# Two-layer hybrid-attention transformer with RoPE, RMS norms and squared-ReLU MLP

A Trainium2 kernel in raw Bass, and a series of changes to it. Each change is traced through the code, then its result is given.

The kernel keeps the activations `x` in SBUF and runs two layers, each with an input projection, attention over two sets of heads, an output projection and an MLP, and then a final norm. Weights stream into a four-slot ring `raw`; they are split into a high part `w_hi` and a low part `w_lo`, and the tensor engine forms each product with them from high-high, high-low and low-high matmuls into PSUM. At the start the tensor engine runs warm-up matmuls, transposes the gain rows into `banks[7]` and transposes the tiles of `x` into `banks[4:8]`, from which the scalar and vector engines build the two halves of `xt`. Each engine has its own instruction stream, and explicit semaphores order them: loads raise counts such as `tile_loaded` and `raw_ready`, copies raise `tile_hi` and `hi_done`, subtractions raise `split_done`, and transposes raise `turned`.

## The inputs

The reference program's inputs, by name, type and shape:

~~~text
x: float32 [1, 256, 1024]
attn_norm: float32 [2, 1024]
w_in: float32 [2, 1024, 3072]
moba_out_norm: float32 [2, 512]
dil_out_norm: float32 [2, 512]
w_out: float32 [2, 1024, 1024]
mlp_norm: float32 [2, 1024]
w_up: float32 [2, 1024, 4096]
w_down: float32 [2, 4096, 1024]
final_norm: float32 [1024]
~~~

## The kernel

This version passes the check below. Parts that the changes do not touch are left out, as marked.

~~~python
import math
import numpy as np
import concourse.bass as bass
from concourse import mybir
from contextlib import ExitStack
F32 = mybir.dt.float32
F32R = mybir.dt.float32r
BF16 = mybir.dt.bfloat16
ALU = mybir.AluOpType
ACT = mybir.ActivationFunctionType
P = 128
D_MODEL = 1024
SEQ = 256
DEPTH = 2
HEAD_DIM = 64
HALF = HEAD_DIM // 2
N_HEADS = D_MODEL // HEAD_DIM
SET_HEADS = N_HEADS // 2
D_SET = SET_HEADS * HEAD_DIM
D_FF = 4 * D_MODEL
SCALE = HEAD_DIM ** -0.5
DILATED_CONFIGS = ((128, 1), (512, 4), (2048, 16))
ROPE_THETA = 10000.0
NORM_EPS = 1e-6
NEG_INF = -1e30
TOK = SEQ // P
KT = D_MODEL // P
BANK = 512
CHUNK = 2048
UNIT = CHUNK // 2
RING = 4
UNITS_HELD = 2 * RING
GROUPS = 3 * D_MODEL // BANK
IN_CHUNKS = 2 * GROUPS
OUT_CHUNKS = D_MODEL * D_MODEL // (P * CHUNK)
ATT_UNITS = 2 * (IN_CHUNKS + OUT_CHUNKS)
UPS = D_FF // BANK * 2
CHUNKS = IN_CHUNKS + OUT_CHUNKS + 2 * UPS
UNITS = 2 * CHUNKS
FIRST_UP = IN_CHUNKS + OUT_CHUNKS
WARM_UP = 8
HI_AHEAD = 6
LO_AHEAD = 4
VISITS = CHUNKS // RING
MLP_TURNS = (UPS - 2) // 2
SPLIT_TURNS = MLP_TURNS - 1
GROUP_COLUMNS = [3, 4, 5, 0, 1, 2]
ROPE_GROUPS = {0: 0, 1: 1, 3: 2, 4: 3}
V_GROUPS = {2: 0, 5: 1}
QK_STEPS = [19, 21, 23, 25, 29, 31, 33, 35, 43, 44, 45, 46, 48, 49, 50, 51]
QK_AT = {s: h for h, s in enumerate(QK_STEPS)}
NORM_AT = {s + 1: h for s, h in QK_AT.items()}
TURN_GROUP = 4
TURN_GROUPS = 3 * N_HEADS // TURN_GROUP
TURN_RING = 3 * 4 // TURN_GROUP
PT_AT = {s + 3 + h // 12: h - h // 4 - 1 for s, h in QK_AT.items() if h % 4}
PV_AT = {29: (0, 1), 42: (2, 3), 50: (4, 5), 56: (6, 7)}
QUADS_AT = {19: 0, 29: 4, 42: 8, 48: 12}
SQUARES_LATE = {30: (0, 1), 43: (2, 3), 51: (4, 5), 57: (6, 7)}
LAST_PAIR = {p: pairs[-1] for pairs in PV_AT.values() for p in pairs}
CROSS_AT = [{36: ((4, 0),), 40: ((4, 1),)},
            {8: ((0, 0), (0, 1)), 13: ((1, 0),), 16: ((1, 1),), 36: ((4, 0),), 40: ((4, 1),)}]
SUM_AT = [{36: (4, 0), 40: (4, 1)},
          {8: (0, 0), 9: (0, 1), 14: (1, 0), 16: (1, 1), 36: (4, 0), 40: (4, 1)}]
APART = {(l, *half): n for n, (l, half) in enumerate((l, half) for l in range(DEPTH) for half in SUM_AT[l].values())}
ROPE_ROW = 9
ROPE_AT = {10: (0, 0), 14: (1, 0), 15: (0, 1), 18: (1, 1), 28: (3, 0), 32: (3, 1), 37: (4, 0), 41: (4, 1)}
ROPE_ORDER = {half: n for n, half in enumerate(ROPE_AT.values())}
V_AT = {8 * g + 4 * t + 4: (g, t) for g in V_GROUPS for t in range(TOK)}
TAIL = 56
STAT_D = 47
X_AT = {TAIL + n: n for n in range(2 * TOK)}
PAIRS = N_HEADS // 2
SET_PAIRS = PAIRS // 2
SET_ADDS = SET_PAIRS - 1
HI_LATE = {28: 3, 30: 2}
HI_AT = {s + HI_LATE.get(s, int(s % 8 in (0, 4))): s // 2 + HI_AHEAD for s in range(0, 2 * ATT_UNITS, 2)}
TR_X, TR_M, TRS = 0, KT, 2 * KT
ST_X, ST_D, ST_A, ST_M, STATS = 0, 1, 2, 3, 4
def hybrid_kernel(nc, x_d, w_in, w_out, w_up, w_down, final_g, gain_rows_d, ident_d, masks_d, rope_d,
                  out_d):
    ctx = ExitStack()
    with ctx:
        def sb(name, shape, dt=F32):
            return ctx.enter_context(nc.sbuf_tensor(name, [P, *shape], dt))
        def sem(name):
            return ctx.enter_context(nc.semaphore(name))
# ... lines 88 to 119 left out
        gain_rows = ctx.enter_context(nc.sbuf_tensor("gain_rows", [n_gains, P], F32))
# ... lines 121 to 130 left out
        psum = ctx.enter_context(nc.psum_tensor("psum", [P, 8, BANK], F32))
# ... lines 132 to 135 left out
        stat = o_bank[:, 0:TOK]
        x_banks, m_banks = banks[4:8], banks[0:4]
        up_banks = [psum[:, 4:6, :], psum[:, 6:8, :]]
        x_loaded = [sem(f"x_loaded{n}") for n in range(3)]
        masks_loaded = sem("masks_loaded")
        gains_loaded = sem("gains_loaded")
        rope_loaded = sem("rope_loaded")
        final_gain_loaded = sem("final_gain_loaded")
        powers_set = sem("powers_set")
        ones_set = sem("ones_set")
        gains_turned = sem("gains_turned")
        gains_kept = sem("gains_kept")
        raw_ready = [sem(f"raw_ready{n}") for n in range(RING)]
        tile_loaded = [sem(f"tile_loaded{n}") for n in range(3)]
        tiles_loaded = sem("tiles_loaded")
        tile_hi = sem("tile_hi")
        tile_split = sem("tile_split")
        ident_made = sem("ident_made")
        first_lo_half = sem("first_lo_half")
        first_ready = [sem(f"first_ready{n}") for n in range(2)]
        first_hi = sem("first_hi")
        hi_done = sem("hi_done")
        split_done = sem("split_done")
        weights_used = sem("weights_used")
        half_done = sem("half_done")
        x_updated = sem("x_updated")
        x_mid = sem("x_mid")
        x_d_added = sem("x_d_added")
        turned = sem("turned")
# ... lines 165 to 207 left out
        def used(l, u):
            return l * UNITS + u + (1 + UNITS_HELD)
        def group_bank(g, t):
            return banks[3 * t]
        def qk_banks(g, hg):
            first = 2 * hg + 4 * int(g == 1)
            return psum[:, first:first + 2, :]
        def qk_half(l, g, hg):
            return l * 8 + ROPE_ORDER[g, hg]
        def as_loaded(part):
            return part.rearrange("p (n i c) -> p n i c", i=2, c=HALF)
        def halves_apart(unit):
            return unit.rearrange("p (i n c) -> p n i c", i=2, c=HALF)
        def tile_apart(w, k):
            part = slice(k // 2 % 2 * UNIT, (k // 2 % 2 + 1) * UNIT)
            return halves_apart(w[:, k // 4, part])[:, k % 2 * SET_HEADS:(k % 2 + 1) * SET_HEADS, :, :]
        def turns_heads(c):
            return isinstance(c, int) and c < IN_CHUNKS and c // 2 in ROPE_GROUPS
        def turn_blocks(j):
            first = j % TURN_RING * TURN_GROUP
            return range(first, first + TURN_GROUP)
        def last_head(j):
            return (TURN_GROUP * (j + 1) - 1) // 3
        def turned_through(h):
            return (3 * h + 2) // TURN_GROUP + 1
        def buffer_left(l, g, hg):
            return max(qk_half(l_, *half) + 1 for l_ in range(l + 1) for half in ROPE_ORDER
                       if half[1] == hg and qk_half(l_, *half) < qk_half(l, g, hg))
        def score_bank(h):
            return banks[(1, 2, 4, 5)[h % 4]]
        def half_group(l, g):
            return l * (GROUPS - 1) + g
        def turned_tile(x_or_m, k):
            return x_or_m[k % 4][:, k // 4 * SEQ:(k // 4 + 1) * SEQ]
        def o_tile(p):
            return o_bank[:, p % 2 * SEQ:(p % 2 + 1) * SEQ]
        def o_gain(p):
            column = p + (2 * KT + SET_PAIRS if p < SET_PAIRS else 2 * KT - SET_PAIRS)
            return gains[:, column:column + 1]
        def visit(l, c):
            return l * (16 * VISITS) + 16 * (c // RING + 1)
        def wait_all(eng, constant, *others):
            values = [eng.compute_val(value) for _, value in others]
            eng.wait_ge(*constant)
            for (other, _), value in zip(others, values):
                eng.wait_ge(other, value)
        @block.sync
        def _(sp):
            sp.dma_start(x[:, :, 0:SEQ], x_v[:, :, 0:SEQ]).then_inc(x_loaded[0], 16)
            sp.dma_start(x[:, :, SEQ:BANK], x_v[:, :, SEQ:BANK]).then_inc(x_loaded[1], 16)
            def load(l, c, slot, src, k, after_first=False):
                pool_too = [(first_lo_half, l)] if after_first and l > 0 else []
                wait_all(sp, (split_done, UNITS_HELD), (split_done, l * UNITS + c * 2 + 2), *pool_too)
                sp.dma_start(raw[:, slot, :].rearrange("p (k n) -> p k n", k=k), src)\
                    .then_inc(raw_ready[slot], 16)
            def at(view, l):
                return view[bass.ds(l, 1)].rearrange("a p k n -> p (a k) n")
            for l in range(DEPTH):
                cols = slice(GROUP_COLUMNS[0] * BANK, (GROUP_COLUMNS[0] + 1) * BANK)
                if l == 0:
                    for k in range(2, 4):
                        part = slice(k * BANK, (k + 1) * BANK)
                        sp.dma_start(raw[:, 0, part].rearrange("p (k n) -> p k n", k=1),
                                     at(in_v[:, :, k:k + 1, cols], l)).then_inc((tile_loaded[2], raw_ready[0])[k - 2], 16)
                    sp.dma_start(x[:, :, BANK:D_MODEL], x_v[:, :, BANK:D_MODEL]).then_inc(x_loaded[2], 16)
                    for half in range(2):
                        k = 4 + 2 * half
                        sp.dma_start(raw[:, 1, half * UNIT:(half + 1) * UNIT].rearrange("p (k n) -> p k n", k=2),
                                     at(in_v[:, :, k:k + 2, cols], l))\
                            .then_inc((tiles_loaded, raw_ready[1])[half], 16)
                else:
                    wait_all(sp, (split_done, UNITS_HELD), (split_done, l * UNITS + 2))
                    sp.dma_start(raw[:, 0, 0:BANK].rearrange("p (k n) -> p k n", k=1),
                                 at(in_v[:, :, 0:1, cols], l)).then_inc(first_ready[0], 16)
                    sp.dma_start(raw[:, 0, BANK:UNIT].rearrange("p (k n) -> p k n", k=1),
                                 at(in_v[:, :, 1:2, cols], l)).then_inc(first_ready[1], 16)
                    sp.dma_start(raw[:, 0, UNIT:CHUNK].rearrange("p (k n) -> p k n", k=2),
                                 at(in_v[:, :, 2:4, cols], l)).then_inc(raw_ready[0], 16)
                for c in range(2 if l == 0 else 1, IN_CHUNKS):
                    cols = GROUP_COLUMNS[c // 2] * BANK
                    load(l, c, c % RING, at(in_v[:, :, 4 * (c % 2):4 * (c % 2) + 4, cols:cols + BANK], l), 4,
                         after_first=c == RING)
                    if l == 0 and c == RING - 1:
                        sp.dma_start(rope_tab[:, :, :], rope_d).then_inc(rope_loaded, 16)
                        sp.dma_start(masks[:, :, :], masks_d).then_inc(masks_loaded, 16)
                for n in range(OUT_CHUNKS):
                    c = IN_CHUNKS + n
                    k = 2 * ((n + 2) % OUT_CHUNKS)
                    load(l, c, c % RING, at(out_v[:, :, k:k + 2, :], l), 2)
                def load_up(l, c, i, slot):
                    src = up_v[bass.ds(l, 1), :, :, bass.ds(i * SEQ, SEQ)]
                    load(l, c, slot, src.rearrange("a p k n -> p (a k) n"), KT)
                def load_down(l, c, i, slot):
                    src = down_v[bass.ds(l, 1), :, bass.ds(i * 2, 2), :]
                    load(l, c, slot, src.rearrange("a p k n -> p (a k) n"), 2)
                load_up(l, FIRST_UP, 0, FIRST_UP % RING)
                with sp.Fori(0, MLP_TURNS) as j:
                    c = j * 4 + (FIRST_UP + 1)
                    load_up(l, c, j * 2 + 1, 1)
# ... lines 307 to 311 left out
                load_down(l, CHUNKS - 1, UPS - 1, 3)
            sp.dma_start(final_gain[:, :], final_g.rearrange("(a n) -> a n", a=1).broadcast_to([P, D_MODEL]))\
                .then_inc(final_gain_loaded, 16)
            def store(t, n):
                cols = slice(n * BANK, (n + 1) * BANK)
                sp.dma_start(out_d[0][t * P:(t + 1) * P, cols], x[:, t, cols]).then_inc(out_written, 16)
            sp.wait_ge(final_by_act, 1)
            store(0, 1)
            sp.wait_ge(final_by_dve, 1)
            store(0, 0)
            sp.wait_ge(final_by_dve, 2)
            store(1, 0)
            sp.wait_ge(out_written, 16 * 4)
        @block.gpsimd
        def _(pool):
            pool.memset(ones[:, :], 1.0).then_inc(powers_set, 1)
            pool.memset(powers[:, 0, :], -0.5).then_inc(powers_set, 1)
            pool.memset(powers[:, 1, :], -1.0).then_inc(powers_set, 1)
            pool.wait_ge(powers_set, 3)
            pool.affine_select(ident[:, :], ones[:, :].broadcast_to([P, P]), [[-1, P]], ALU.is_equal, 0.0,
                               base=0, channel_multiplier=1).then_inc(ident_made, 1)
            def inverse_rms(l, n, width=D_MODEL):
                if n in (ST_X, ST_M):
                    wait_all(pool, (powers_set, 3), (summed, l * 2 + int(n == ST_M) + 2))
                    pool.tensor_scalar(means[:, n, :], sums[:, n, :], 1.0 / width, NORM_EPS,
                                       ALU.mult, ALU.add).then_inc(mean_done, 1)
                pool.wait_ge(mean_done, l * STATS + n + 1)
                pool.tensor_tensor(rstd[:, n, :], means[:, n, :], powers[:, int(n == ST_M), :],
                                   ALU.pow).then_inc(rstd_done, 1)
            def rope_sum(l, g, hg):
                j, n = ROPE_GROUPS[g], qk_half(l, g, hg)
                pool.wait_ge(rope_terms, n + 1)
                if l > 0 or j > 1:
                    pool.wait_ge(scored, l * N_HEADS + (4 * hg + 4 if j > 1 else 4 * hg + 4 - SET_HEADS))
                dst = (q_t, k_t)[j % 2][:, hg, :, :]
                a, b = (r[:, n % 2, :].rearrange("p (i t) -> p i t", i=2) for r in (rope_a, rope_b))
                pool.tensor_tensor(dst[:, 0, :], a[:, 0, :], b[:, 1, :], ALU.subtract)
                pool.tensor_tensor(dst[:, 1, :], a[:, 1, :], b[:, 0, :], ALU.add).then_inc(rope_done, 1)
            def add_squares(l, p):
                st, n = divmod(p, SET_PAIRS)
                pool.wait_ge(o_squared, l * PAIRS + p + 1)
                before = (l * 2 + st) * SET_ADDS + n - 1
                if before > 0:
                    pool.wait_ge(o_sums_added, before)
                if n == 1 and before > 0:
                    pool.wait_ge(o_summed, l * 2 + st)
                pool.tensor_tensor(o_sum[:, :], o_sq[:, 0, :] if n == 1 else o_sum[:, :], o_sq[:, n % 2, :],
                                   ALU.add).then_inc(o_sums_added, 1)
            for l in range(DEPTH):
                if l > 0:
                    pool.wait_ge(hi_done, l * UNITS + 1)
                    pool.tensor_tensor(tile_apart(w_lo, 1), as_loaded(raw[:, 0, BANK:UNIT]),
                                       tile_apart(w_hi, 1).bitcast(F32), ALU.subtract)\
                        .then_inc(first_lo_half, 1)
                inverse_rms(l, ST_X)
                for g, hg in ROPE_ORDER:
                    rope_sum(l, g, hg)
                    if (g, hg) == (3, 0):
                        add_squares(l, 1)
                add_squares(l, 2)
                add_squares(l, 3)
                inverse_rms(l, ST_D)
                for p in range(SET_PAIRS + 1, PAIRS):
                    add_squares(l, p)
                inverse_rms(l, ST_A)
                inverse_rms(l, ST_M)
            for t in range(TOK):
                pool.wait_ge(mean_done, DEPTH * STATS + t + 1)
                pool.tensor_tensor(rstd[:, ST_X, t:t + 1], means[:, ST_X, t:t + 1], powers[:, 0, t:t + 1],
                                   ALU.pow).then_inc(rstd_done, 1)
        @block.scalar
        def _(act):
            for k in range(2):
                cols = slice(GROUP_COLUMNS[0] * BANK, (GROUP_COLUMNS[0] + 1) * BANK)
                act.dma_start(raw[:, 0, k * BANK:(k + 1) * BANK], w_in[0, k * P:(k + 1) * P, cols])\
                    .then_inc(tile_loaded[k], 16)
                if k == 0:
                    act.dma_start(gain_rows[:, :], gain_rows_d).then_inc(gains_loaded, 16)
            act.wait_ge(powers_set, 3)
            act.activation(squares[:, 0, 0:TOK], powers[:, 0, :], ACT.Copy).then_inc(summed, 1)
            act.sem_inc(p_copied, 1)
            act.sem_inc(exp_done, 2)
            def hi(l, c, slot, half, seen=None):
                if seen is not None:
                    act.wait_ge(raw_ready[slot], seen)
                act.wait_ge(weights_used, l * UNITS + c * 2 + (half + 1))
                part = slice(half * UNIT, (half + 1) * UNIT)
                dst, src = w_hi[:, slot, part], raw[:, slot, part]
                if turns_heads(c):
                    dst, src = halves_apart(dst), as_loaded(src)
                act.copy(dst, src).then_inc(hi_done, 1)
            def turned_to_hi(l, n, tile, dst, gain):
                act.wait_ge(turned, l * TRS + n + 1)
                if n == TR_X:
                    act.wait_ge(gains_done, l + 1)
                act.activation(dst, tile, ACT.Copy, scale=gains[:, gain:gain + 1]).then_inc(turned_hi, 1)
            def o_square(l, p):
                added = (l * 2 + p // SET_PAIRS) * SET_ADDS + (p % SET_PAIRS // 2)
                if added > 0:
                    act.wait_ge(o_sums_added, added)
                act.activation(o_sq[:, p % 2, :], o_tile(p), ACT.Square).then_inc(o_squared, 1)
            def o_to_hi(l, p):
                act.activation(ot_hi[:, p, :], o_tile(p), ACT.Copy, scale=o_gain(p)).then_inc(o_hi_done, 1)
            def square_sums(l, n):
                act.wait_ge(summed, l * 2 + int(n == ST_M) + 1)
                for t in range(TOK):
                    last = act.activation(squares[:, t, :], x[:, t, :], ACT.Square,
                                          accum_out=sums[:, n, t:t + 1])
                last.then_inc(summed, 1)
            for l in range(DEPTH):
                def x_to_hi(l, k):
                    turned_to_hi(l, TR_X + k, turned_tile(x_banks, k), xt[:, k, 0, :], k)
                def tile_to_hi(k, loaded):
                    act.wait_ge(*loaded)
                    part = slice(k % 4 * BANK, (k % 4 + 1) * BANK)
                    act.copy(tile_apart(w_hi, k), as_loaded(raw[:, k // 4, part]))\
                        .then_inc(hi_done if k % 2 else tile_hi, 1)
                if l == 0:
                    act.wait_ge(weights_used, UNITS_HELD)
                    for k in range(4):
                        tile_to_hi(k, (*[(sem_, 16) for sem_ in tile_loaded], (raw_ready[0], 16))[k])
                        x_to_hi(l, k)
                    tile_to_hi(4, (tiles_loaded, 16))
                    x_to_hi(l, 4)
                    x_to_hi(l, 5)
                    tile_to_hi(5, (tiles_loaded, 16))
                    x_to_hi(l, 6)
                    x_to_hi(l, 7)
                else:
                    act.wait_ge(weights_used, l * UNITS + 1)
                    act.wait_ge(first_ready[0], l * 16)
                    act.copy(tile_apart(w_hi, 0), as_loaded(raw[:, 0, 0:BANK])).then_inc(first_hi, 1)
                    act.wait_ge(first_ready[1], l * 16)
                    act.copy(tile_apart(w_hi, 1), as_loaded(raw[:, 0, BANK:UNIT])).then_inc(hi_done, 1)
                    for k in range(4):
                        x_to_hi(l, k)
                for u in range(3 if l == 0 else 1, HI_AHEAD):
                    hi(l, u // 2, u // 2 % RING, u % 2, visit(l, u // 2))
                    if l > 0 and u == 2:
                        for k in range(4, KT):
                            x_to_hi(l, k)
                square_sums(l, ST_X)
                for s in range(2 * ATT_UNITS):
                    if s in V_AT:
                        g, t = V_AT[s]
                        if t == 0:
                            act.wait_ge(half_done, half_group(l, g))
                        else:
                            act.wait_ge(weights_used, used(l, 4 * g + 3))
                        act.wait_ge(rstd_done, l * STATS + ST_X + 1)
                        act.activation(v[:, V_GROUPS[g], t, :], group_bank(g, t)[:, :], ACT.Copy,
                                       scale=rstd[:, ST_X, t:t + 1]).then_inc(v_done, 1)
                    for g, hg in CROSS_AT[l].get(s, ()):
                        if g > 0 and hg == 0:
                            act.wait_ge(half_done, half_group(l, g))
                        else:
                            act.wait_ge(weights_used, used(l, 4 * g + 3))
                        if hg + l > 0 or g > 0:
# ... lines 470 to 504 left out
                def h_to_hi(l, i, b, c_up):
                    act.wait_ge(weights_used, used(l, c_up * 2 + 1))
                    act.copy(up_cross[:, :, :], up_banks[b][:, :, SEQ:2 * SEQ]).then_inc(cross_copied, 1)
                    act.wait_ge(h_done, l * UPS + i + 1)
                    act.wait_ge(weights_used, used(l, i * 4 + (2 * (FIRST_UP - 2) + 1)))
                    act.copy(h_hi[:, b, :, :], up_sq[:, :, :]).then_inc(h_hi_done, 1)
                def hi_chunk(l, c, slot, seen):
                    for half in range(2):
                        hi(l, c, slot, half, seen if half == 0 else None)
# ... lines 514 to 543 left out
        def _(dve):
            dve.sem_inc(split_done, UNITS_HELD)
            dve.sem_inc(x_updated, 2 * TOK)
            def lo(l, c, slot, half):
                dve.wait_ge(hi_done, l * UNITS + c * 2 + (half + 1))
                part = slice(half * UNIT, (half + 1) * UNIT)
                lo_t, src, hi_t = w_lo[:, slot, part], raw[:, slot, part], w_hi[:, slot, part].bitcast(F32)
# ... lines 551 to 553 left out
            def turned_to_lo(l, n, tile, hi_t, lo_t, gain, left):
                dve.wait_ge(turned_hi, l * TRS + left + 1)
                dve.scalar_tensor_tensor(out=lo_t, in0=tile, scalar=gains[:, gain:gain + 1],
                                         in1=hi_t.bitcast(F32), op0=ALU.mult, op1=ALU.subtract)\
                    .then_inc(turned_lo, 1)
            def x_to_lo(l, tr, tiles, k, gain0):
                turned_to_lo(l, tr + k, turned_tile(tiles, k), xt[:, k, 0, :], xt[:, k, 1, :], gain0 + k, tr + k)
            def o_to_lo(l, p):
                dve.wait_ge(o_hi_done, l * PAIRS + LAST_PAIR[p] + 1)
                dve.scalar_tensor_tensor(out=ot_lo[:, p, :], in0=o_tile(p), scalar=o_gain(p),
                                         in1=ot_hi[:, p, :].bitcast(F32), op0=ALU.mult, op1=ALU.subtract)\
                    .then_inc(o_split, 1)
            def o_mean(l, n, stat):
                dve.wait_ge(o_summed, l * 2 + int(n == ST_A) + 1)
                dve.tensor_scalar(means[:, n, :], stat, 1.0 / D_SET, NORM_EPS, ALU.mult, ALU.add)\
                    .then_inc(mean_done, 1)
# ... lines 570 to 577 left out
            def add_to_x(bank, t, n, stat, done):
                part = x[:, t, n * BANK:(n + 1) * BANK]
                dve.scalar_tensor_tensor(out=part, in0=bank[:, :], scalar=rstd[:, stat, t:t + 1], in1=part,
                                         op0=ALU.mult, op1=ALU.add).then_inc(done, 1)
# ... lines 582 to 588 left out
            def add_cross(l, g, hg):
                dve.wait_ge(cross_kept, APART[l, g, hg] + 1)
                dve.tensor_tensor(qk_raw[:, hg, :, :], qk_banks(g, hg)[:, :, 0:SEQ], qk_raw[:, hg, :, :], ALU.add)\
                    .then_inc(acc_summed, 1)
            def rope_products(l, g, hg):
# ... lines 594 to 597 left out
                if (l, g, hg) in APART:
                    dve.wait_ge(acc_summed, APART[l, g, hg] + 1)
                    raw_qk = qk_raw[:, hg, :, :]
                else:
                    early = hg == 0 and g > 0
                    dve.wait_ge(*((half_done, half_group(l, g)) if early else (weights_used, used(l, 4 * g + 3))))
                    if g == 3:
                        raw_qk = group_bank(g, hg)[:, :].rearrange("p (i t) -> p i t", i=2)
                    else:
                        raw_qk = qk_banks(g, hg)[:, :, 0:SEQ]
                a, b = (r[:, n % 2, :].rearrange("p (i t) -> p i t", i=2) for r in (rope_a, rope_b))
# ... lines 609 to 611 left out
            def first_lo(l):
                dve.wait_ge(first_hi, l)
                dve.tensor_tensor(tile_apart(w_lo, 0), as_loaded(raw[:, 0, 0:BANK]),
                                  tile_apart(w_hi, 0).bitcast(F32), ALU.subtract).then_inc(split_done, 1)
            dve.memset(squares[:, 1, 0:BANK], 1.0).then_inc(ones_set, 1)
            dve.wait_ge(gains_turned, 1)
            dve.tensor_copy(gains[:, :], banks[7][:, 0:layer_gains]).then_inc(gains_done, 1)
            def keep_gains():
                dve.tensor_copy(gains_all[:, 0:n_gains], banks[7][:, 0:n_gains])
                dve.tensor_copy(gains_all[:, n_gains:n_gains + layer_gains], banks[7][:, 0:layer_gains])\
                    .then_inc(gains_kept, 1)
            for l in range(DEPTH):
                def tile_to_lo(k):
                    dve.wait_ge(*((hi_done, k // 2 + 1) if k % 2 else (tile_hi, k // 2 + 1)))
                    part = slice(k % 4 * BANK, (k % 4 + 1) * BANK)
                    dve.tensor_tensor(tile_apart(w_lo, k), as_loaded(raw[:, k // 4, part]),
                                      tile_apart(w_hi, k).bitcast(F32), ALU.subtract)\
                        .then_inc(split_done if k % 2 else tile_split, 1)
                def x_lo(k):
                    x_to_lo(l, TR_X, x_banks, k, 0)
                if l == 0:
                    dve.wait_ge(gains_done, 1)
                    for k in range(4):
                        tile_to_lo(k)
                        x_lo(k)
                        if k == 0:
                            keep_gains()
                    tile_to_lo(4)
                    x_lo(4)
                    x_lo(5)
                    tile_to_lo(5)
                    x_lo(6)
                    x_lo(7)
                else:
                    lo(l, 0, 0, 1)
                    lo(l, 1, 1, 0)
                    for k in range(4, KT):
                        x_lo(k)
                lo(l, 1, 1, 1)
                for s in range(2 * ATT_UNITS):
# ... lines 652 to 672 left out
                    if s in ROPE_AT:
                        rope_products(l, *ROPE_AT[s])
                    if s % 2 == 1 and u < 2 * FIRST_UP + 1:
                        lo(l, u // 2, u // 2 % RING, u % 2)
                    if s in PV_AT:
# ... lines 678 to 712 left out
                def h_to_lo(l, i, b):
                    dve.wait_ge(h_hi_done, l * UPS + i + 1)
                    dve.tensor_tensor(h_lo[:, b, :, :], up_sq[:, :, :],
                                      h_hi[:, b, :, :].bitcast(F32), ALU.subtract).then_inc(h_split, 1)
                def lo_chunk(l, c, slot):
                    for half in range(2):
                        lo(l, c, slot, half)
                def slice_and_split(l, i, b, c, slot):
                    square_relu(l, i, b)
                    lo(l, c, slot, 0)
                    h_to_lo(l, i, b)
                    lo(l, c, slot, 1)
# ... lines 725 to 741 left out
                if l + 1 < DEPTH:
                    for n in range(2):
                        for t in range(TOK):
                            if (n, t) == (1, 1):
                                for k in range(4):
                                    x_to_lo(l + 1, TR_X, x_banks, k, 0)
                                dve.wait_ge(weights_used, used(l, UNITS - 1))
                            else:
                                dve.wait_ge(acc_mlp_done, l * 3 + 2 * n + t + 1)
                            add_to_x(acc_d[t][n], t, n, ST_M, x_updated)
            def last_update(t, n):
                l = DEPTH - 1
                if (t, n) == (1, 1):
                    dve.wait_ge(weights_used, used(l, UNITS - 1))
                else:
                    dve.wait_ge(acc_mlp_done, l * 3 + 2 * t + n + 1)
                add_to_x(acc_d[t][n], t, n, ST_M, x_updated)
            def final_mean(t):
                dve.wait_ge(summed, DEPTH * 2 + 2 * t + 3)
                dve.scalar_tensor_tensor(out=means[:, ST_X, t:t + 1], in0=sums[:, 0, t:t + 1], scalar=NORM_EPS,
                                         in1=sums[:, 1, t:t + 1], op0=ALU.add, op1=ALU.add)\
                    .then_inc(mean_done, 1)
            def gain_only(t):
                dve.wait_ge(x_updated, 2 * TOK * DEPTH + 2 * t + 2)
                dve.tensor_tensor(rope_a[:, t, :], x[:, t, BANK:D_MODEL], final_gain[:, BANK:D_MODEL], ALU.mult)\
                    .then_inc(x_gained, 1)
            def gain_and_norm(t):
                dve.wait_ge(rstd_done, DEPTH * STATS + t + 1)
                dve.scalar_tensor_tensor(out=x[:, t, 0:BANK], in0=x[:, t, 0:BANK], scalar=rstd[:, ST_X, t:t + 1],
                                         in1=final_gain[:, 0:BANK], op0=ALU.mult, op1=ALU.mult)\
                    .then_inc(final_by_dve, 1)
# ... lines 773 to 780 left out
            final_mean(1)
            gain_and_norm(0)
            gain_and_norm(1)
        @block.tensor
        def _(pe):
            pe.sem_inc(weights_used, UNITS_HELD)
            pe.sem_inc(p_turned, TURN_RING)
            pe.sem_inc(pv_done, 4)
            pe.wait_ge(ones_set, 1)
            def warm_up(n):
                for _ in range(n):
                    pe.matmul(banks[6][:, :], squares[:, 1, 0:P], squares[:, 1, 0:BANK], start=True, stop=True)
            warm_up(8)
            pe.wait_ge(ident_made, 1)
            def unit_ready(l, c, half):
                pe.wait_ge(split_done, l * UNITS + c * 2 + (half + 1 + UNITS_HELD))
            def three(out, s_hi, s_lo, m_hi, m_lo, first, last):
                pe.matmul(out, s_hi, m_hi, start=first, stop=False)
                pe.matmul(out, s_hi, m_lo, start=False, stop=False)
                return pe.matmul(out, s_lo, m_hi, start=False, stop=last)
            def turn(out, src, k):
                for t in range(TOK):
                    last = pe.transpose(out[:, t * P:(t + 1) * P], src[:, t, k * P:(k + 1) * P], ident[:, :])
                return last
            def turn_x(tiles, ks):
                for k in ks:
                    turn(turned_tile(tiles, k), x, k).then_inc(turned, 1)
            def feature_tile(w, k, slot, hg, i):
                first = k % 4 // 2 * UNIT + i * BANK + (k % 2 * 2 + hg) * P
                return w[:, slot, first:first + P]
            def with_both(g, k, slot, hg, i, first):
                return pe.matmul(qk_banks(g, hg)[:, i, :], feature_tile(w_hi, k, slot, hg, i),
                                 xt[:, k, :, :].rearrange("p a b -> p (a b)"), start=first, stop=False)
            def with_lo(g, k, slot, hg, i):
                return pe.matmul(qk_banks(g, hg)[:, i, SEQ:2 * SEQ], feature_tile(w_lo, k, slot, hg, i), xt[:, k, 0, :],
                                 start=False, stop=k == KT - 1)
            def both_tiles(g, k, slot, hg):
                for i in range(2):
                    with_both(g, k, slot, hg, i, k == 0)
                for i in range(2):
                    last = with_lo(g, k, slot, hg, i)
                return last
            def half_in_one_bank(hg, i, k, slot):
                out = group_bank(3, hg)[:, i * SEQ:(i + 1) * SEQ]
                return three(out, feature_tile(w_hi, k, slot, hg, i), feature_tile(w_lo, k, slot, hg, i),
                             xt[:, k, 0, :], xt[:, k, 1, :], k == 0, k == KT - 1)
            def together(g, k, slot, hg, i):
                return three(qk_banks(g, hg)[:, i, 0:SEQ], feature_tile(w_hi, k, slot, hg, i),
                             feature_tile(w_lo, k, slot, hg, i), xt[:, k, 0, :], xt[:, k, 1, :], k == 0, k == KT - 1)
            def first_project_in(k):
                slot = k // 4
                tiles = [(hg, i) for hg in range(2) for i in range(2)]
                pe.wait_ge((tile_hi, hi_done)[k % 2], k // 2 + 1)
                pe.wait_ge(turned_hi, k + 1)
                for hg, i in tiles:
                    pe.matmul(qk_banks(0, hg)[:, i, 0:SEQ], feature_tile(w_hi, k, slot, hg, i), xt[:, k, 0, :],
                              start=k == 0, stop=False)
                if k % 2 == 0:
                    pe.wait_ge(tile_split, k // 2 + 1)
                else:
                    unit_ready(0, k // 4, k // 2 % 2)
                for hg, i in tiles:
                    pe.matmul(qk_banks(0, hg)[:, i, 0:SEQ], feature_tile(w_lo, k, slot, hg, i), xt[:, k, 0, :],
                              start=False, stop=False)
                pe.wait_ge(turned_lo, k + 1)
                for hg, i in tiles:
                    last = pe.matmul(qk_banks(0, hg)[:, i, 0:SEQ], feature_tile(w_hi, k, slot, hg, i),
                                     xt[:, k, 1, :], start=False, stop=False)
                if k % 2 == 1:
                    last.then_inc(weights_used, 1)
            def project_in(l, s):
# ... lines 852 to 855 left out
                half, j = s % 8 // 4, s % 4
                if half == 0 and g == 3 and j < 2:
                    unit_ready(l, 2 * g + j, 1)
                elif half == 0 and g != 3:
                    unit_ready(l, 2 * g + j // 2, j % 2)
                if j == 0:
                    if g == 1 and half == 1:
                        pe.wait_ge(rope_scaled, l + 1)
                    elif g == 2:
# ... lines 865 to 923 left out
            def project_out(l, acc, k, u, t, n, first, last):
                c = u // 2
                cols = slice((u % 2) * UNIT + n * BANK, (u % 2) * UNIT + (n + 1) * BANK)
                tok = slice(t * P, (t + 1) * P)
                return three(acc[t][n][:, :], ot_hi[:, k, tok], ot_lo[:, k, tok],
                             w_hi[:, c % RING, cols], w_lo[:, c % RING, cols], first, last)
# ... lines 930 to 993 left out
            def up_row(l, c, slot, b, k):
                if k % 4 == 0:
                    unit_ready(l, c, k // 4)
                cols = [slice(k * SEQ + f * P, k * SEQ + (f + 1) * P) for f in range(2)]
                for f in range(2):
                    pe.matmul(up_banks[b][:, f, :], w_hi[:, slot, cols[f]],
                              xt[:, k, :, :].rearrange("p a b -> p (a b)"), start=k == 0, stop=False)
                for f in range(2):
                    last = pe.matmul(up_banks[b][:, f, SEQ:2 * SEQ], w_lo[:, slot, cols[f]], xt[:, k, 0, :],
                                     start=False, stop=k == KT - 1)
                if k % 4 == 3:
                    last.then_inc(weights_used, 1)
            def up(l, c, slot, b):
                for k in range(KT):
                    up_row(l, c, slot, b, k)
            def down(l, i, c, slot, b, first=False, last=False):
                pe.wait_ge(h_split, l * UPS + i + 1)
                if last:
                    unit_ready(l, c, 1)
                    for step in range(2 * TOK):
                        n, t = divmod(step, TOK) if l + 1 < DEPTH else (step % 2, step // 2)
                        if step == 2 * TOK - 1 and l + 1 < DEPTH:
                            pe.wait_ge(x_updated, l * 4 + 6)
                            turn_x(x_banks, range(4))
                        for j in range(2):
                            cols = slice(j * UNIT + n * BANK, j * UNIT + (n + 1) * BANK)
                            tok = slice(t * P, (t + 1) * P)
                            mm = three(acc_d[t][n][:, :], h_hi[:, b, j, tok], h_lo[:, b, j, tok],
                                       w_hi[:, slot, cols], w_lo[:, slot, cols], False, j == 1)
                        if step < 2 * TOK - 1:
                            mm.then_inc(acc_mlp_done, 1)
                    mm.then_inc(weights_used, 2)
                    return
                for j in range(2):
                    unit_ready(l, c, j)
                    for t in range(TOK):
                        for n in range(2):
                            cols = slice(j * UNIT + n * BANK, j * UNIT + (n + 1) * BANK)
                            tok = slice(t * P, (t + 1) * P)
                            mm = three(acc_d[t][n][:, :], h_hi[:, b, j, tok], h_lo[:, b, j, tok],
                                       w_hi[:, slot, cols], w_lo[:, slot, cols], first and j == 0, False)
                    mm.then_inc(weights_used, 1)
            for l in range(DEPTH):
                for s in range(4 * IN_CHUNKS):
                    if s == 0 and l == 0:
                        pe.wait_ge(x_loaded[0], 16)
                        turn_x(x_banks, range(1))
                        pe.wait_ge(gains_loaded, 16)
                        pe.transpose(banks[7][:, 0:n_gains], gain_rows[:, :], ident[0:n_gains, 0:n_gains])\
                            .then_inc(gains_turned, 1)
                        turn_x(x_banks, range(1, 2))
                        warm_up(1)
                    if s == 1 and l == 0:
                        pe.wait_ge(x_loaded[1], 16)
                        turn_x(x_banks, range(2, 3))
                        pe.wait_ge(gains_kept, 1)
                        turn_x(x_banks, range(3, 4))
                    if s == (3 if l == 0 else 2):
                        pe.wait_ge(x_loaded[2], 16)
                        pe.wait_ge(x_updated, l * 4 + 4)
                        pe.wait_ge(turned_lo, l * TRS + TR_X + 4)
                        turn_x(x_banks, range(4, KT))
                    project_in(l, s)
                    attention(l, s)
                for t in range(TOK):
                    for n in range(2):
                        if t == 0:
                            pe.wait_ge(v_done, l * 4 + 2 + n + 1)
                        else:
                            pe.wait_ge(masked, l * N_HEADS + SET_HEADS + 4 + n + 1)
                        for k in range(4):
# ... lines 1065 to 1075 left out
                def first_tokens(k):
                    unit_ready(l, (u0 + k) // 2, k % 2)
                    pe.wait_ge(o_split, l * PAIRS + SET_PAIRS + k + 1)
                    for n in range(2):
                        project_out(l, acc_a, 4 + k, u0 + k, 0, n, k == 0, False)
# ... lines 1081 to 1116 left out
def shape_constants():
# ... lines 1118 to 1121 left out
    rope = np.ascontiguousarray(np.tile(rope, (P // HALF, 1, 1)))
# ... lines 1123 to 1128 left out
_INS = ["x", "w_in", "w_out", "w_up", "w_down", "final_norm"]
def kernel(**inputs):
# ... lines 1131 to 1140 left out
    args = [nc.dram_tensor(n, a.shape, _mybir.dt.from_np(a.dtype), kind="ExternalInput").ap()
            for n, a in arrays.items()]
    args.append(nc.dram_tensor("out", (1, SEQ, D_MODEL), _mybir.dt.float32, kind="ExternalOutput").ap())
# ... lines 1144 to 1147 left out
~~~

## The check

Each version is built for the chip and then run in the instruction-level simulator with its race detector on. The run must end, and the outputs must be finite and agree with the reference within bounds. A version can fail by a data race (a PSUM bank conflict among them), a semaphore race, a deadlock, NaN or inf, wrong values, a read of memory that it has not written, or a refusal by the build. The simulator fills memory that was never written with NaN and refuses most reads of bytes that still belong to an earlier tile.

## Change 1, to the kernel above

~~~diff
--- before.py
+++ after.py
@@ -790,7 +790,7 @@
             def warm_up(n):
                 for _ in range(n):
                     pe.matmul(banks[6][:, :], squares[:, 1, 0:P], squares[:, 1, 0:BANK], start=True, stop=True)
-            warm_up(8)
+            warm_up(6)
             pe.wait_ge(ident_made, 1)
             def unit_ready(l, c, half):
                 pe.wait_ge(split_done, l * UNITS + c * 2 + (half + 1 + UNITS_HELD))
~~~

The change cuts the first run of warm-up matmuls on the tensor engine, issued after the wait on `ones_set`, from eight to six. Two things are to be checked: whether the values that `warm_up` leaves in `banks[6]` are read by nothing before they are overwritten, and whether every wait that orders the tensor engine's later work holds independently of the number of warm-up matmuls.

`pe.matmul(banks[6][:, :], squares[:, 1, 0:P], squares[:, 1, 0:BANK], start=True, stop=True)` rewrites all 512 columns of `banks[6]` each time. `x_banks` is `banks[4:8]`, so later transposes on the same engine put tile 2 in columns 0 to 255 of that bank and tile 6 in columns 256 to 511. Their first reader, `turned_to_hi`, waits for `turned` at 3 and at 7, which `turn_x` raises with those transposes. The gains use `banks[7]` and tiles 0 and 1 use banks 4 and 5, so the warm-up products are overwritten unread.

The warm-up matmul carries no `then_inc`, so no count depends on how many are issued. `pe.wait_ge(ones_set, 1)` stands before the first and covers the memset of its operand. `ident_made` is raised by GpSimd alone. The scalar engine overwrites `squares[:, 1, :]` in `square_sums`, after `x_to_hi(l, 7)` has waited for `turned` at 8. The TensorE page of the Trainium skill says that matmuls complete in program order, so every warm-up read is over by then, whether six or eight were issued.

Verdict: it passes the check.

Result: the version passed the check.

## Change 2, on top of change 1

~~~diff
--- before.py
+++ after.py
@@ -38,7 +38,6 @@
 CHUNKS = IN_CHUNKS + OUT_CHUNKS + 2 * UPS
 UNITS = 2 * CHUNKS
 FIRST_UP = IN_CHUNKS + OUT_CHUNKS
-WARM_UP = 8
 HI_AHEAD = 6
 LO_AHEAD = 4
 VISITS = CHUNKS // RING
@@ -253,6 +252,7 @@
                 eng.wait_ge(other, value)
         @block.sync
         def _(sp):
+            sp.dma_start(gain_rows[:, :], gain_rows_d).then_inc(gains_loaded, 16)
             sp.dma_start(x[:, :, 0:SEQ], x_v[:, :, 0:SEQ]).then_inc(x_loaded[0], 16)
             sp.dma_start(x[:, :, SEQ:BANK], x_v[:, :, SEQ:BANK]).then_inc(x_loaded[1], 16)
             def load(l, c, slot, src, k, after_first=False):
@@ -265,10 +265,6 @@
             for l in range(DEPTH):
                 cols = slice(GROUP_COLUMNS[0] * BANK, (GROUP_COLUMNS[0] + 1) * BANK)
                 if l == 0:
-                    for k in range(2, 4):
-                        part = slice(k * BANK, (k + 1) * BANK)
-                        sp.dma_start(raw[:, 0, part].rearrange("p (k n) -> p k n", k=1),
-                                     at(in_v[:, :, k:k + 1, cols], l)).then_inc((tile_loaded[2], raw_ready[0])[k - 2], 16)
                     sp.dma_start(x[:, :, BANK:D_MODEL], x_v[:, :, BANK:D_MODEL]).then_inc(x_loaded[2], 16)
                     for half in range(2):
                         k = 4 + 2 * half
@@ -381,12 +377,10 @@
                                    ALU.pow).then_inc(rstd_done, 1)
         @block.scalar
         def _(act):
-            for k in range(2):
+            for k in range(4):
                 cols = slice(GROUP_COLUMNS[0] * BANK, (GROUP_COLUMNS[0] + 1) * BANK)
                 act.dma_start(raw[:, 0, k * BANK:(k + 1) * BANK], w_in[0, k * P:(k + 1) * P, cols])\
-                    .then_inc(tile_loaded[k], 16)
-                if k == 0:
-                    act.dma_start(gain_rows[:, :], gain_rows_d).then_inc(gains_loaded, 16)
+                    .then_inc((*tile_loaded, raw_ready[0])[k], 16)
             act.wait_ge(powers_set, 3)
             act.activation(squares[:, 0, 0:TOK], powers[:, 0, :], ACT.Copy).then_inc(summed, 1)
             act.sem_inc(p_copied, 1)
@@ -428,8 +422,11 @@
                         .then_inc(hi_done if k % 2 else tile_hi, 1)
                 if l == 0:
                     act.wait_ge(weights_used, UNITS_HELD)
-                    for k in range(4):
-                        tile_to_hi(k, (*[(sem_, 16) for sem_ in tile_loaded], (raw_ready[0], 16))[k])
+                    x_to_hi(l, 0)
+                    x_to_hi(l, 1)
+                    tile_to_hi(1, (tile_loaded[1], 16))
+                    for k in (2, 3):
+                        tile_to_hi(k, (tile_loaded[2], 16) if k == 2 else (raw_ready[0], 16))
                         x_to_hi(l, k)
                     tile_to_hi(4, (tiles_loaded, 16))
                     x_to_hi(l, 4)
@@ -631,10 +628,12 @@
                     x_to_lo(l, TR_X, x_banks, k, 0)
                 if l == 0:
                     dve.wait_ge(gains_done, 1)
+                    dve.wait_ge(tile_loaded[0], 16)
+                    dve.tensor_copy(tile_apart(w_hi, 0), as_loaded(raw[:, 0, 0:BANK])).then_inc(tile_hi, 1)
                     for k in range(4):
                         tile_to_lo(k)
                         x_lo(k)
-                        if k == 0:
+                        if k == 1:
                             keep_gains()
                     tile_to_lo(4)
                     x_lo(4)
@@ -1036,16 +1035,17 @@
             for l in range(DEPTH):
                 for s in range(4 * IN_CHUNKS):
                     if s == 0 and l == 0:
-                        pe.wait_ge(x_loaded[0], 16)
-                        turn_x(x_banks, range(1))
                         pe.wait_ge(gains_loaded, 16)
                         pe.transpose(banks[7][:, 0:n_gains], gain_rows[:, :], ident[0:n_gains, 0:n_gains])\
                             .then_inc(gains_turned, 1)
-                        turn_x(x_banks, range(1, 2))
+                        warm_up(1)
+                        pe.wait_ge(x_loaded[0], 16)
+                        turn_x(x_banks, range(2))
                         warm_up(1)
                     if s == 1 and l == 0:
                         pe.wait_ge(x_loaded[1], 16)
                         turn_x(x_banks, range(2, 3))
+                    if s == 2 and l == 0:
                         pe.wait_ge(gains_kept, 1)
                         turn_x(x_banks, range(3, 4))
                     if s == (3 if l == 0 else 2):
~~~

The change moves the gain and first weight loads between queues, gives weight tile 0's high-part copy to the vector engine, and reorders the opening transposes. Two things are to be checked: whether each waited-for count of `tile_hi` is reached only once the tile it stands for is in `w_hi`, and whether the gains in `banks[7]` stay intact until `keep_gains` has copied them.

`tile_hi` has two producers here. The vector engine's `dve.tensor_copy(tile_apart(w_hi, 0), as_loaded(raw[:, 0, 0:BANK]))` adds one for tile 0, and the scalar engine's `tile_to_hi` adds one each for tiles 2 and 4. `tile_to_lo(0)` and `first_project_in(0)` both wait for 1. Before copying tile 2, the scalar engine awaits `powers_set`, the initial `weights_used`, `turned` at 1 and 2, `gains_done`, `tile_loaded[1]` and `tile_loaded[2]`. `gains_done` is raised ahead of the vector engine's copy, and the others come from GpSimd, the tensor engine and loads.

None of these follows the copy of tile 0 or the vector engine's wait for it. Tile 2's increment can arrive before the vector engine has finished its copy of tile 0. Count 1 then stands for tile 2, and the tensor engine reads tile 0 of `w_hi` before it is written.

For the gains, tiles 0 to 2 and the warm-ups use banks 4 to 6. Tile 3, the next writer of `banks[7]`, stands behind `pe.wait_ge(gains_kept, 1)`, so that place holds. The shared count on `tile_hi` leaves the waits ambiguous.

Verdict: it fails with a semaphore race.

Result: the version failed with a semaphore race.

~~~text
SemaphoreRace: Activation (I-493) increments semaphore 119:tile_hi from 1 to 2 and is not ordered after DVE (I-1435)'s wait for it >= 1, which can be met by DVE (I-1433) (incremented it to 1) and also by this update: on hardware the wait may pass after either.
~~~

## Change 3, to the kernel above

~~~diff
--- before.py
+++ after.py
@@ -38,7 +38,6 @@
 CHUNKS = IN_CHUNKS + OUT_CHUNKS + 2 * UPS
 UNITS = 2 * CHUNKS
 FIRST_UP = IN_CHUNKS + OUT_CHUNKS
-WARM_UP = 8
 HI_AHEAD = 6
 LO_AHEAD = 4
 VISITS = CHUNKS // RING
@@ -149,6 +148,7 @@
         tile_loaded = [sem(f"tile_loaded{n}") for n in range(3)]
         tiles_loaded = sem("tiles_loaded")
         tile_hi = sem("tile_hi")
+        first_tile_hi = sem("first_tile_hi")
         tile_split = sem("tile_split")
         ident_made = sem("ident_made")
         first_lo_half = sem("first_lo_half")
@@ -253,6 +253,7 @@
                 eng.wait_ge(other, value)
         @block.sync
         def _(sp):
+            sp.dma_start(gain_rows[:, :], gain_rows_d).then_inc(gains_loaded, 16)
             sp.dma_start(x[:, :, 0:SEQ], x_v[:, :, 0:SEQ]).then_inc(x_loaded[0], 16)
             sp.dma_start(x[:, :, SEQ:BANK], x_v[:, :, SEQ:BANK]).then_inc(x_loaded[1], 16)
             def load(l, c, slot, src, k, after_first=False):
@@ -265,10 +266,6 @@
             for l in range(DEPTH):
                 cols = slice(GROUP_COLUMNS[0] * BANK, (GROUP_COLUMNS[0] + 1) * BANK)
                 if l == 0:
-                    for k in range(2, 4):
-                        part = slice(k * BANK, (k + 1) * BANK)
-                        sp.dma_start(raw[:, 0, part].rearrange("p (k n) -> p k n", k=1),
-                                     at(in_v[:, :, k:k + 1, cols], l)).then_inc((tile_loaded[2], raw_ready[0])[k - 2], 16)
                     sp.dma_start(x[:, :, BANK:D_MODEL], x_v[:, :, BANK:D_MODEL]).then_inc(x_loaded[2], 16)
                     for half in range(2):
                         k = 4 + 2 * half
@@ -381,12 +378,10 @@
                                    ALU.pow).then_inc(rstd_done, 1)
         @block.scalar
         def _(act):
-            for k in range(2):
+            for k in range(4):
                 cols = slice(GROUP_COLUMNS[0] * BANK, (GROUP_COLUMNS[0] + 1) * BANK)
                 act.dma_start(raw[:, 0, k * BANK:(k + 1) * BANK], w_in[0, k * P:(k + 1) * P, cols])\
-                    .then_inc(tile_loaded[k], 16)
-                if k == 0:
-                    act.dma_start(gain_rows[:, :], gain_rows_d).then_inc(gains_loaded, 16)
+                    .then_inc((*tile_loaded, raw_ready[0])[k], 16)
             act.wait_ge(powers_set, 3)
             act.activation(squares[:, 0, 0:TOK], powers[:, 0, :], ACT.Copy).then_inc(summed, 1)
             act.sem_inc(p_copied, 1)
@@ -428,8 +423,11 @@
                         .then_inc(hi_done if k % 2 else tile_hi, 1)
                 if l == 0:
                     act.wait_ge(weights_used, UNITS_HELD)
-                    for k in range(4):
-                        tile_to_hi(k, (*[(sem_, 16) for sem_ in tile_loaded], (raw_ready[0], 16))[k])
+                    x_to_hi(l, 0)
+                    x_to_hi(l, 1)
+                    tile_to_hi(1, (tile_loaded[1], 16))
+                    for k in (2, 3):
+                        tile_to_hi(k, (tile_loaded[2], 16) if k == 2 else (raw_ready[0], 16))
                         x_to_hi(l, k)
                     tile_to_hi(4, (tiles_loaded, 16))
                     x_to_hi(l, 4)
@@ -622,7 +620,7 @@
                     .then_inc(gains_kept, 1)
             for l in range(DEPTH):
                 def tile_to_lo(k):
-                    dve.wait_ge(*((hi_done, k // 2 + 1) if k % 2 else (tile_hi, k // 2 + 1)))
+                    dve.wait_ge(*((hi_done, k // 2 + 1) if k % 2 else (tile_hi, k // 2) if k else (first_tile_hi, 1)))
                     part = slice(k % 4 * BANK, (k % 4 + 1) * BANK)
                     dve.tensor_tensor(tile_apart(w_lo, k), as_loaded(raw[:, k // 4, part]),
                                       tile_apart(w_hi, k).bitcast(F32), ALU.subtract)\
@@ -631,10 +629,12 @@
                     x_to_lo(l, TR_X, x_banks, k, 0)
                 if l == 0:
                     dve.wait_ge(gains_done, 1)
+                    dve.wait_ge(tile_loaded[0], 16)
+                    dve.tensor_copy(tile_apart(w_hi, 0), as_loaded(raw[:, 0, 0:BANK])).then_inc(first_tile_hi, 1)
                     for k in range(4):
                         tile_to_lo(k)
                         x_lo(k)
-                        if k == 0:
+                        if k == 1:
                             keep_gains()
                     tile_to_lo(4)
                     x_lo(4)
@@ -830,7 +830,7 @@
             def first_project_in(k):
                 slot = k // 4
                 tiles = [(hg, i) for hg in range(2) for i in range(2)]
-                pe.wait_ge((tile_hi, hi_done)[k % 2], k // 2 + 1)
+                pe.wait_ge(*((hi_done, k // 2 + 1) if k % 2 else (tile_hi, k // 2) if k else (first_tile_hi, 1)))
                 pe.wait_ge(turned_hi, k + 1)
                 for hg, i in tiles:
                     pe.matmul(qk_banks(0, hg)[:, i, 0:SEQ], feature_tile(w_hi, k, slot, hg, i), xt[:, k, 0, :],
@@ -1036,16 +1036,17 @@
             for l in range(DEPTH):
                 for s in range(4 * IN_CHUNKS):
                     if s == 0 and l == 0:
-                        pe.wait_ge(x_loaded[0], 16)
-                        turn_x(x_banks, range(1))
                         pe.wait_ge(gains_loaded, 16)
                         pe.transpose(banks[7][:, 0:n_gains], gain_rows[:, :], ident[0:n_gains, 0:n_gains])\
                             .then_inc(gains_turned, 1)
-                        turn_x(x_banks, range(1, 2))
+                        warm_up(1)
+                        pe.wait_ge(x_loaded[0], 16)
+                        turn_x(x_banks, range(2))
                         warm_up(1)
                     if s == 1 and l == 0:
                         pe.wait_ge(x_loaded[1], 16)
                         turn_x(x_banks, range(2, 3))
+                    if s == 2 and l == 0:
                         pe.wait_ge(gains_kept, 1)
                         turn_x(x_banks, range(3, 4))
                     if s == (3 if l == 0 else 2):
~~~

The change moves the opening loads between queues, gives weight tile 0's high-part copy to the vector engine under a new semaphore, and reorders the opening transposes. Two things are to be checked: whether the counts awaited on `first_tile_hi` and `tile_hi` each stand for the tile then read, and whether `gains_kept` is reachable and protects `banks[7]` until `keep_gains` has run.

`first_tile_hi` is raised once, by the vector engine's copy of tile 0, and `tile_to_lo(0)` and `first_project_in(0)` wait for 1 on it. `tile_hi` is raised only by the scalar engine, to 1 after tile 2 and to 2 after tile 4; the waits use `k // 2`, which is 1 for tile 2 and 2 for tile 4. Odd tiles 1, 3 and 5 raise `hi_done` to 1, 2 and 3, matching `k // 2 + 1`. Each count has one producer, which raises it in tile order, so each stands for the tile read.

The tensor engine awaits `gains_kept` in step 2, with tiles 0 to 2 already transposed. Ahead of `keep_gains` the vector engine needs `gains_turned`, `gains_done`, `tile_loaded[0]`, `first_tile_hi`, `hi_done` at 1 and `turned_hi` at 1 and 2. The tensor engine raises `gains_turned` in step 0, and the scalar engine supplies the last two sets from `turned` at 1 and 2 and `tile_loaded[1]`, none of which needs step 2, so no circle forms. Until then the transposes of `x` and the warm-ups touch banks 4 to 6. Tile 3, which overwrites `banks[7]`, follows the wait, and `gains_kept` rides on the second copy in `keep_gains`.

Verdict: it passes the check.

Result: the version passed the check.

## Change 4, to the kernel above

~~~diff
--- before.py
+++ after.py
@@ -1041,11 +1041,14 @@
                         pe.wait_ge(gains_loaded, 16)
                         pe.transpose(banks[7][:, 0:n_gains], gain_rows[:, :], ident[0:n_gains, 0:n_gains])\
                             .then_inc(gains_turned, 1)
-                        turn_x(x_banks, range(1, 2))
+                        warm_up(1)
+                        pe.wait_ge(x_loaded[0], 16)
+                        turn_x(x_banks, range(2))
                         warm_up(1)
                     if s == 1 and l == 0:
                         pe.wait_ge(x_loaded[1], 16)
                         turn_x(x_banks, range(2, 3))
+                    if s == 2 and l == 0:
                         pe.wait_ge(gains_kept, 1)
                         turn_x(x_banks, range(3, 4))
                     if s == (3 if l == 0 else 2):
~~~

The change replaces the opening transpose of x tile 1 by a warm-up matmul, a wait on `x_loaded[0]` and `turn_x` over tiles 0 and 1, and moves tile 3's transpose to step 2. Two things are to be checked: whether each count of `turned` stands for the tile that `turned_to_hi` then reads, and whether no tile in `x_banks` is written while another engine may read it.

`turn_x` raises `turned` once per tile, and `turn_x(x_banks, range(1))` still stands at the top of step 0. The new `turn_x(x_banks, range(2))` transposes tile 0 again. The counts therefore read: 1 and 2 for tile 0, 3 for tile 1, 4 for tile 2, 5 for tile 3. `turned_to_hi` waits for `n + 1`, so from tile 1 on each wait passes one tile early.

For tile 1 the scalar engine passes at 2 and may read `banks[5]`, which nothing has written before tile 1's transposes. For tile 3 it passes at 4, raised in step 1, and reads 256 columns of `banks[7]`. Tile 3's transposes come in step 2, behind step 1's projection and `pe.wait_ge(gains_kept, 1)`. Until then only the gain transpose has written that bank, in `0:n_gains`; `gain_rows` has `n_gains` partitions, so that is at most 128 columns. Either read can take in PSUM that nothing has written.

There is a second fault: tile 0 in `banks[4]` is rewritten with no wait for the scalar engine's read, which `turned` at 1 allows. That puts the same values over written memory, so it leaves nothing unwritten, whereas the read of unwritten columns is refused as it is made.

Verdict: it reads memory that it has not written, or goes out of bounds.

Result: the version read memory that it had not written, or went out of bounds.

~~~text
RuntimeError: Attempt to read data for psum tensor psum (id: 1) accessed memory that's partially uninitialized
~~~

## Change 5, on top of change 3

~~~diff
--- before.py
+++ after.py
@@ -148,7 +148,6 @@
         tile_loaded = [sem(f"tile_loaded{n}") for n in range(3)]
         tiles_loaded = sem("tiles_loaded")
         tile_hi = sem("tile_hi")
-        first_tile_hi = sem("first_tile_hi")
         tile_split = sem("tile_split")
         ident_made = sem("ident_made")
         first_lo_half = sem("first_lo_half")
@@ -266,6 +265,10 @@
             for l in range(DEPTH):
                 cols = slice(GROUP_COLUMNS[0] * BANK, (GROUP_COLUMNS[0] + 1) * BANK)
                 if l == 0:
+                    for k in range(2, 4):
+                        part = slice(k * BANK, (k + 1) * BANK)
+                        sp.dma_start(raw[:, 0, part].rearrange("p (k n) -> p k n", k=1),
+                                     at(in_v[:, :, k:k + 1, cols], l)).then_inc((tile_loaded[2], raw_ready[0])[k - 2], 16)
                     sp.dma_start(x[:, :, BANK:D_MODEL], x_v[:, :, BANK:D_MODEL]).then_inc(x_loaded[2], 16)
                     for half in range(2):
                         k = 4 + 2 * half
@@ -620,7 +623,7 @@
                     .then_inc(gains_kept, 1)
             for l in range(DEPTH):
                 def tile_to_lo(k):
-                    dve.wait_ge(*((hi_done, k // 2 + 1) if k % 2 else (tile_hi, k // 2) if k else (first_tile_hi, 1)))
+                    dve.wait_ge(*((hi_done, k // 2 + 1) if k % 2 else (tile_hi, k // 2 + 1)))
                     part = slice(k % 4 * BANK, (k % 4 + 1) * BANK)
                     dve.tensor_tensor(tile_apart(w_lo, k), as_loaded(raw[:, k // 4, part]),
                                       tile_apart(w_hi, k).bitcast(F32), ALU.subtract)\
@@ -630,7 +633,7 @@
                 if l == 0:
                     dve.wait_ge(gains_done, 1)
                     dve.wait_ge(tile_loaded[0], 16)
-                    dve.tensor_copy(tile_apart(w_hi, 0), as_loaded(raw[:, 0, 0:BANK])).then_inc(first_tile_hi, 1)
+                    dve.tensor_copy(tile_apart(w_hi, 0), as_loaded(raw[:, 0, 0:BANK])).then_inc(tile_hi, 1)
                     for k in range(4):
                         tile_to_lo(k)
                         x_lo(k)
@@ -830,7 +833,7 @@
             def first_project_in(k):
                 slot = k // 4
                 tiles = [(hg, i) for hg in range(2) for i in range(2)]
-                pe.wait_ge(*((hi_done, k // 2 + 1) if k % 2 else (tile_hi, k // 2) if k else (first_tile_hi, 1)))
+                pe.wait_ge((tile_hi, hi_done)[k % 2], k // 2 + 1)
                 pe.wait_ge(turned_hi, k + 1)
                 for hg, i in tiles:
                     pe.matmul(qk_banks(0, hg)[:, i, 0:SEQ], feature_tile(w_hi, k, slot, hg, i), xt[:, k, 0, :],
@@ -1036,6 +1039,8 @@
             for l in range(DEPTH):
                 for s in range(4 * IN_CHUNKS):
                     if s == 0 and l == 0:
+                        pe.wait_ge(x_loaded[0], 16)
+                        turn_x(x_banks, range(1))
                         pe.wait_ge(gains_loaded, 16)
                         pe.transpose(banks[7][:, 0:n_gains], gain_rows[:, :], ident[0:n_gains, 0:n_gains])\
                             .then_inc(gains_turned, 1)
~~~

The change adds sync-queue loads of weight tiles 2 and 3 and an opening transpose of x tile 0, and signals the vector engine's tile 0 copy on `tile_hi` instead of `first_tile_hi`. Two things are to be checked: whether awaited counts of `tile_loaded[2]` and `raw_ready[0]` prove that the bytes read have landed, and whether each count of `turned` stands for the tile then read.

In the version it starts from, the scalar engine's `for k in range(4)` already loads weight tiles 2 and 3 into columns 1024 to 1535 and 1536 to 2047 of `raw[:, 0, :]`, raising `tile_loaded[2]` and `raw_ready[0]` by 16 each. The added sync loop writes those same columns and raises the same semaphores again. It follows three sync loads, the scalar engine's four loads open its own queue, and neither queue has a wait ahead of them. The DMA page of the Trainium skill says that only an awaited completion semaphore orders DMAs from different queues, so two writes of `raw` are unordered. Each count gets 32 from these loads, and a wait for 16 can pass on parts of each load.

`turn_x(x_banks, range(1))` followed by `turn_x(x_banks, range(2))` transposes tile 0 twice, so `turned` at 2 no longer stands for tile 1. `tile_hi` at 1 can also come from the scalar engine's tile 2 instead of the vector engine's tile 0. Both of these faults need loads that have landed; the clashing writes are issued before any wait, so the race on `raw` is met first.

Verdict: it fails with a data race.

Result: the version failed with a data race.

~~~text
RaceCondition: Single-core race (core 0)
WRITE(raw) without proper synchronization with prior op WRITE(raw) that updates tile_loaded2 to 16, but this WRITE only waited on tile_loaded2 >= 0. Both are SDMA packets (numbered per (queue, engine) ring, over the whole run, in the order their producers registered them): prior is packets on HWDGE queue of Activation (qActDynamicHW) engines 0,1,2,3,4,5,6,7,8,9,10,11,12,13,14,15 (#2 on engine 0); current is packets on HWDGE queue of SP (qSPDynamicHW) engines 0,1,2,3,4,5,6,7,8,9,10,11,12,13,14,15 (#3 on engine 0): different DMA queues, and nothing but a waited semaphore orders packets across qu [cut]
[cut]
~~~
